# A change to a kernel

A Trainium2 kernel in raw Bass. Each change is traced through the code before it is run; then its result is given, and at the end why.

## The inputs

From the reference program:

~~~python
D_MODEL = 1024
BATCH = 1
SEQ = 512
DEPTH = 2
N_A = DEPTH // 2
N_B = DEPTH - N_A
HEAD_DIM = 64
MEM_LEN = 256
N_MEM_HEADS = 4
MEM_WIDTH = N_MEM_HEADS * HEAD_DIM
MIX_WIDTH = D_MODEL - MEM_WIDTH
CONV_CH = MIX_WIDTH
CONV_WIDTH = 31
N_FOX_HEADS = MIX_WIDTH // HEAD_DIM
D_FF = 2816
FFN_CONV_WIDTH = 3
BLOCK_Q = 128
RMS_EPS = 1e-6
LN_EPS = 1e-5
ROPE_THETA = 10000.0
N_SB_HEADS = D_MODEL // (2 * HEAD_DIM)
N_DSA_HEADS = D_MODEL // (2 * HEAD_DIM)
N_IDX_HEADS = 4
IDX_DIM = 64
DSA_TOPK_MAX = 256
N_DIFF_HEADS = D_MODEL // (2 * HEAD_DIM)
DIFF_DIM = HEAD_DIM
D_FF_2 = ((-(-8 * D_MODEL // 3)) + 255) // 256 * 256
SB_W = N_SB_HEADS * HEAD_DIM
DSA_W = N_DSA_HEADS * HEAD_DIM
EVEN_SPLITS = (SB_W, SB_W, SB_W, DSA_W, HEAD_DIM, HEAD_DIM, N_IDX_HEADS * IDX_DIM, IDX_DIM, N_IDX_HEADS)
EVEN_IN = sum(EVEN_SPLITS)
EVEN_OUT = SB_W + DSA_W
DIFF_W = N_DIFF_HEADS * 2 * DIFF_DIM
N_EVEN = (DEPTH + 1) // 2
N_ODD = DEPTH // 2
ALPHA = (2 * DEPTH) ** 0.25
def setup_inputs(seed=0):
    out = dict(first_inputs(seed))
    for name, value in second_inputs(seed + 1).items():
        if name != "x":
            out[name + "_2"] = value
    return out
def setup_inputs(seed=0):
    import zlib
    import numpy as np
    out = dict(_drawn_inputs(seed))
    spreads = {}
    factors = {'b_glu': 3.468,
     'ln_b': 3.742,
     'g_kv': 2.741,
     'g_mem': 8.0,
     'b_mod_2': 4.014,
     'lam_q1_2': 6.522,
     'lam_k1_2': 5.073,
     'lam_q2_2': 4.9,
     'lam_k2_2': 8.0,
     'subln_g_2': 22.841,
     'b_dw_f': 3.641}
    for name, (base, spread) in spreads.items():
        noise = np.random.default_rng([zlib.crc32(name.encode()), seed]).standard_normal(out[name].shape)
        drawn = base * np.exp(spread * noise) if base else spread * noise
        out[name] = jnp.asarray(drawn.astype(out[name].dtype))
    for name, factor in factors.items():
        out[name] = (out[name] * factor).astype(out[name].dtype)
    return out
~~~

## The kernel

This version passes the check below. Parts that the changes do not touch are left out, as marked.

~~~python
import itertools
import math
from contextlib import ExitStack
import concourse.bass as bass
from concourse import mybir
F32 = mybir.dt.float32
F32R = mybir.dt.float32r
B16 = mybir.dt.bfloat16
I32 = mybir.dt.int32
ACT = mybir.ActivationFunctionType
ALU = mybir.AluOpType
AX = mybir.AxisListType
P = 128
# ... lines 14 to 16 left out
QT = SEQ // P
# ... lines 18 to 26 left out
RING = 6
OUT_BANK = 7
# ... lines 29 to 38 left out
STRIP = 256
# ... lines 40 to 50 left out
def build(nc, a, out):
    ctx = ExitStack()
    with ctx:
# ... lines 54 to 65 left out
        before = sb("before", [P, P])
# ... lines 67 to 83 left out
        eps_rms, eps_ln = small[:, 0:1], small[:, 1:2]
# ... lines 85 to 177 left out
        with ExitStack() as main:
            difQ = sb("difQ", [P, 8, SEQ], F32, main)
            difK = sb("difK", [P, 8, SEQ], F32, main)
            difV = sb("difV", [P, QT, D], F32, main)
            pick_mean = sb("pick_mean", [P, 8, 32], F32, main)
# ... lines 183 to 192 left out
        ps = ctx.enter_context(nc.psum_tensor("ps", [P, 8, SEQ], F32))
        angle = probsT[:, :, :, :].rearrange("p a b n -> p (a b) n")
        ff_tmp = tmpB[:, 2:4, :]
        def col(name, k):
            k = k + row_of[name]
            return cols[:, k:k + 1] if isinstance(k, int) else cols[:, bass.ds(k, 1)]
# ... lines 199 to 228 left out
        bank_read = [Signal("bank_read%d" % b, "pool") for b in range(RING)]
# ... lines 230 to 233 left out
        scaled, normed, gate_ready = Signal("scaled", "dve"), Signal("normed", "dve"), Signal("gate_ready", "dve")
        heads_taken, rows_in = Signal("heads_taken", "act"), Signal("rows_in", "pe")
        summed, sums_in, turned_heads = Signal("summed", "pe"), Signal("sums_in", "pe"), Signal("turned_heads", "pe")
        logits_in, turned_in, value_in = Signal("logits_in", "pe"), Signal("turned_in", "pe"), Signal("value_in", "pe")
# ... lines 238 to 246 left out
        squares, roots, highs = Signal("squares", "act"), Signal("roots", "act"), Signal("highs", "act")
# ... lines 248 to 253 left out
        sums_added, acc_ready, inverted = Signal("sums_added", "dve"), Signal("acc_ready", "dve"), Signal("inverted", "dve")
# ... lines 255 to 365 left out
        class Run:
# ... lines 367 to 389 left out
            def multiply_gated(self, pe, pair, srcH, srcL, gate):
# ... lines 391 to 394 left out
                def high(tile, k):
                    dst, operands = into[tile]
                    pe.matmul(dst, *operands(wH, srcH, k), start=(k == order[0]), stop=False)
# ... lines 398 to 400 left out
                def low(tile, k):
                    dst, operands = into[tile]
                    return pe.matmul(dst, *operands(wH, srcL, k), start=False, stop=(k == order[-1]))
# ... lines 404 to 474 left out
        class Gate:
# ... lines 476 to 478 left out
            def high(self, pe, k):
                if 0 <= k - self.first < self.tiles:
                    pe.wait_ge(self.signal_high.sem, self.high0 + k - self.first + 1)
            def low(self, pe, k):
                if 0 <= k - self.first < self.tiles:
                    pe.wait_ge(self.signal_low.sem, self.low0 + k - self.first + 1)
# ... lines 485 to 819 left out
        class TakeFF(Take):
# ... lines 821 to 832 left out
            def bias(self, s, f):
# ... lines 834 to 858 left out
            def low(self, dve, s):
                dve.wait_ge(ff_high.sem, self.gate.high0 + s + 1)
                dve.tensor_tensor(gL[:, s, :], ff_tmp[:, s % 2, :], gH[:, s, :].bitcast(F32), ALU.subtract).then_inc(ff_low.sem, 1)
            def vector(self, dve):
# ... lines 863 to 865 left out
                for s in range(self.count + 1):
                    u, v = s % 2, (s - 1) % 2
                    if s < self.count:
# ... lines 869 to 871 left out
                        for tile in st.tiles:
                            dve.wait_ge(tile_done.sem, tile.done)
                            last = dve.tensor_tensor(ff_up[:, 2 * u + tile.f, :], ps[:, tile.bank, :], rstd[:, :], ALU.mult)
                            last.then_inc(bank_read[tile.bank].sem, 1)
# ... lines 876 to 901 left out
            def vector_plain(self, dve):
                for s, st in self.numbered():
# ... lines 904 to 907 left out
                    dve.sem_inc(bank_read[gate_in.bank].sem, 1)
                    dve.tensor_tensor(ff_tmp[:, s % 2, :], ps[:, value.bank, :], tmpB[:, s % 2, :], ALU.mult).then_inc(ff_prod.sem, 1)
                    dve.drain().then_inc(bank_read[value.bank].sem, 1)
# ... lines 911 to 923 left out
        def sum_quarters(pe, bank, weight, src, start, stop):
            for g in range(QT):
                last = pe.matmul(ps[GROUP * g:GROUP * g + GROUP, bank, 0:P], weight[:, 0:GROUP], src[:, g * P:g * P + P], start=start, stop=stop)
            return last
        def spread_quarters(pe, bank, src, row=0):
            for g in range(QT):
                r = GROUP * g + row
                last = pe.matmul(ps[:, bank, g * P:g * P + P], ident[:, r:r + 1].broadcast_to([P, P]), src, start=True, stop=True)
            return last
        def keep_busy(pe, bank, count):
            for _ in range(count):
                pe.matmul(ps[:, bank, 0:P], ident[:, :], ident[:, :], start=True, stop=True)
# ... lines 936 to 943 left out
        class LateRoot(Parts):
# ... lines 945 to 955 left out
            def root(self, act):
                fetch_root(act)
                act.wait_ge(summed.sem, self.summed0 + 1)
                act.activation(rstd[:, :], ps[:, 7, :], ACT.Sqrt, bias=eps_rms).then_inc(roots.sem, 1)
                if self.columns:
                    act.wait_ge(summed.sem, self.summed0 + 2)
                    act.activation(rstd_col, ps[:, 6, 0:QT], ACT.Sqrt, bias=eps_rms).then_inc(roots.sem, 1)
            def invert(self, dve):
                dve.wait_ge(roots.sem, self.root0 + 1)
                dve.reciprocal(rstd[:, :], rstd[:, :])
                if self.columns:
                    dve.wait_ge(roots.sem, self.root0 + 2)
                    dve.reciprocal(rstd_col, rstd_col)
                dve.drain().then_inc(inverted.sem, 1)
        class NormParts(Parts):
# ... lines 971 to 981 left out
            def tensor(self, pe):
# ... lines 983 to 988 left out
                if self.bname:
                    for tile in last:
                        pe.wait_ge(bank_read[tile.bank].sem, tile.read)
                        done = sum_quarters(pe, 6, mean_of, xT[:, KD - 2 + tile.f, :], False, tile.f == 1)
                    done.then_inc(summed.sem, 1)
                for tile in last:
                    pe.wait_ge(squares.sem, self.take.square0 + KD - 1 + tile.f)
                    done = sum_quarters(pe, 7, mean_of, tmpA[:, tile.slot, :], False, tile.f == 1)
                done.then_inc(summed.sem, 1)
                if self.bname:
                    pe.wait_ge(means.sem, self.mean0 + 1)
                    pe.wait_ge(squares.sem, self.square0 + 1)
                    spread_quarters(pe, 6, quarter_mean).then_inc(spread_out.sem, 1)
                pe.wait_ge(bank_read[self.following.bank].sem, self.following.free)
                keep_busy(pe, self.following.bank, 4 if self.bname else 6)
                if self.bname:
                    pe.wait_ge(roots.sem, self.root0 + 1)
                else:
                    pe.wait_ge(inverted.sem, self.inverted0 + 1)
                spread_quarters(pe, 7, quarter_inv).then_inc(spread_out.sem, 1)
            def scalar(self, act):
                act.wait_ge(summed.sem, self.summed0 + 1)
                if self.bname:
                    act.activation(quarter_mean, ps[:, 6, 0:P], ACT.Copy).then_inc(means.sem, 1)
                    act.activation(quarter_square, ps[:, 6, 0:P], ACT.Square).then_inc(squares.sem, 1)
                    act.wait_ge(inverted.sem, self.inverted0 + 1)
                    act.activation(quarter_inv, quarter_std, ACT.Sqrt).then_inc(roots.sem, 1)
                else:
                    act.activation(quarter_std, ps[:, 7, 0:P], ACT.Sqrt, bias=eps_rms).then_inc(roots.sem, 1)
                for k in range(KD):
                    act.wait_ge(parts.sem, self.part0 + k + 1)
                    if self.modulated:
                        to_shift = shift_col[:, k:k + 1] if self.bname else mod[:, self.shift + k:self.shift + k + 1]
                        to_scale = mod_plus[:, self.scale + k:self.scale + k + 1]
                        act.activation(hH[:, k, :], xT[:, k, :], ACT.Identity, bias=to_shift, scale=to_scale).then_inc(highs.sem, 1)
                        act.wait_ge(lows.sem, self.gate.low0 + k - 3)
                        act.activation(tmpA[:, k % 4, :], xT[:, k, :], ACT.Identity, bias=to_shift, scale=to_scale).then_inc(plains.sem, 1)
# ... lines 1026 to 1037 left out
            def low(self, dve, k):
                if self.modulated:
                    dve.wait_ge(plains.sem, self.plain0 + k + 1)
                    dve.tensor_tensor(hL[:, k, :], tmpA[:, k % 4, :], hH[:, k, :].bitcast(F32), ALU.subtract).then_inc(lows.sem, 1)
            def vector(self, dve):
                if self.bname:
# ... lines 1044 to 1049 left out
                    dve.wait_ge(squares.sem, self.square0 + 1)
# ... lines 1051 to 1055 left out
                    dve.reciprocal(quarter_std, quarter_var).then_inc(inverted.sem, 1)
                    dve.wait_ge(spread_out.sem, self.spread0 + 1)
                    self.centre(dve, 0)
                else:
                    dve.wait_ge(roots.sem, self.root0 + 1)
                    dve.reciprocal(quarter_inv, quarter_std).then_inc(inverted.sem, 1)
# ... lines 1062 to 1142 left out
        class Pair:
            def __init__(self, q, k, values, out, ready, keys=SEQ, masked=True, row=None, blend=False, folded=False):
# ... lines 1145 to 1147 left out
                self.heads = 1 if blend else 2
        class PairGate:
# ... lines 1150 to 1152 left out
            def high(self, pe, k):
                if k in self.order:
                    pe.wait_ge(highs.sem, self.high0 + self.order.index(k) + 1)
            def low(self, pe, k):
                if k in self.order:
                    pe.wait_ge(lows.sem, self.low0 + self.order.index(k) + 1)
        class Gates(Parts):
            def __init__(self, *gates):
                self.gates, self.gate = gates, self
            def high(self, pe, k):
                for g in self.gates:
                    g.high(pe, k)
            def low(self, pe, k):
                for g in self.gates:
# ... lines 1167 to 1175 stand in the diff
                n = len(self.units)
# ... lines 1177 to 1182 stand in the diff
                                                                                  for s in range(self.slots + 2)] for later in (0, 1, 2, 3)]
                self.logits0, self.max0, self.exp0 = logits_in.reserve(2 * n), max_in.reserve(2 * n), exp_in.reserve(2 * n)
                self.scaled0, self.turned0, self.tact0 = scaled.reserve(n), turned_in.reserve(2 * n), turned_act.reserve(2 * n)
                self.value0 = value_in.reserve(n)
                self.gate = PairGate(pairs) if norm is None else norm.attach(pairs)
                self.taken0 = heads_taken.reserve(len(pairs)) if norm else 0
                self.before = [(bank_read[b], bank_read[b].count) for first in sets for b in (first, first + 1) if b < RING]
                self.last_split, self.last_fill = last_split, fill[-1].strips[-1].tiles[-1] if fill else None
                self.late = late
                self.late_takes = len(set(self.outs)) > 1 and self.norm is None
                self.plan(pace)
            def plan(self, pace):
# ... lines 1195 to 1200 left out
                upto = pace or self.slots
# ... lines 1202 to 1216 left out
            def bank(self, t):
                return self.banks[t]
# ... lines 1219 to 1225 left out
            def logits(self, pe, t):
# ... lines 1227 to 1231 left out
                if not used:
                    for signal, count in self.first_use.get(bank, ()):
                        pe.wait_ge(signal.sem, count)
# ... lines 1235 to 1248 left out
            def turn(self, pe, t):
                n, pair, qt = self.units[t]
                pe.wait_ge(scaled.sem, self.scaled0 + t + 1)
                for hh in range(pair.heads):
                    for k in range(self.seen(t) // P):
                        mm = pe.transpose(ps[:, self.bank(t) + hh, k * P:k * P + P], self.prob(t, hh)[:, k * P:k * P + P], ident[:, :])
                    if t >= self.deep:
                        mm.then_inc(turned_in.sem, 2 // pair.heads)
                if t < self.deep:
                    mm.then_inc(turned_in.sem, 2)
            def value(self, pe, t):
                n, pair, qt = self.units[t]
                pe.wait_ge(turned_act.sem, self.tact0 + 2 * t + 2)
                if t == 0 and self.values_ready:
                    self.values_ready(pe)
                if qt == 0:
                    used = [e for e in range(n) if self.outs[e] == self.outs[n]]
                    if not used:
                        for signal, count in self.first_use.get(self.outs[n], ()):
                            pe.wait_ge(signal.sem, count)
                    elif self.norm is None:
# ... lines 1270 to 1275 stand in the diff
                        lo, rows = (0, P) if pair.blend else (hh * DH, DH)
                        mm = pe.matmul(self.out(n)[lo:lo + rows, qt * P:qt * P + P], pair.values(k, hh),
                                       self.turns[:, t % 2, hh, k * P:k * P + P], start=(k == 0), stop=(k == blocks - 1))
                mm.then_inc(value_in.sem, 1)
            def filling(self, pe):
                for run in self.fill:
                    for st in run.strips:
                        for tile in st.tiles:
                            yield from run.tile_steps(pe, tile, *self.source)
            def tensor(self, pe):
                for signal, count in self.before:
                    pe.wait_ge(signal.sem, count)
# ... lines 1288 to 1303 stand in the diff
                        self.value(pe, t)
                    for _ in range(self.steps[s] - half):
                        next(fill)
                    if self.norm:
                        self.norm.tensor_slot(pe, s)
                    if self.beside:
                        self.beside.tensor_slot(pe, s)
                if self.outs[-2] != OUT_BANK:
                    if self.norm is None:
                        pe.wait_ge(lows.sem, self.gate.low0 + len(self.pairs) - 1)
                    else:
                        pe.wait_ge(heads_taken.sem, self.taken0 + len(self.pairs) - 1)
                if self.beside:
                    self.beside.tensor_rest(pe)
            def copy_turned(self, act, t):
                heads, seen, bank = self.units[t][1].heads, self.seen(t), self.bank(t)
                step = 1 if t >= self.deep else heads
                act.wait_ge(value_in.sem, self.value0 + t - 1)
                for hh in range(0, heads, step):
                    act.wait_ge(turned_in.sem, self.turned0 + 2 * t + 2 * (hh + step) // heads)
                    act.activation(self.turns[:, t % 2, hh:hh + step, 0:seen], ps[:, bank + hh:bank + hh + step, 0:seen], ACT.Copy
                                   ).then_inc(turned_act.sem, 2 * step // heads)
            def scalar(self, act):
                units = len(self.units)
                for s in range(self.slots + 1):
                    done = [self.units[t][0] for t in self.taken_at[s] if self.units[t][2] == QT - 1]
# ... lines 1330 to 1335 left out
                    if s < units:
                        n, pair, qt = self.units[s]
                        seen, bank = self.seen(s), self.bank(s)
                        for hh in range(2):
# ... lines 1340 to 1342 left out
                            act.activation(to, ps[:, bank + hh, 0:seen] if pair.row is None else to, ACT.Exp, bias=neg_max[:, c:c + 1],
                                           scale=1.0 if pair.row is None else -1.0, accum_out=row_sum[:, c:c + 1]).then_inc(exp_in.sem, 1)
# ... lines 1345 to 1358 left out
                    if self.late:
                        self.late.scalar_slot(act, s)
# ... lines 1361 to 1364 left out
            def scale(self, dve, t):
                n, pair, qt = self.units[t]
# ... lines 1367 to 1378 left out
                    dve.tensor_scalar(first, first, inv[:, 0:1], None, ALU.mult)
                    dve.tensor_scalar(second, second, inv[:, 1:2], None, ALU.mult).then_inc(scaled.sem, 1)
            def vector(self, dve):
                units = len(self.units)
                for s in range(self.slots + 1):
# ... lines 1384 to 1389 stand in the diff
                            dve.wait_ge(logits_in.sem, self.logits0 + 2 * s + hh + 1)
                            if pair.row is None:
                                dve.tensor_reduce(m, ps[:, bank + hh, 0:seen], AX.X, ALU.max, negate=True).then_inc(max_in.sem, 1)
                            else:
                                row = chosen[:, qt, 0:seen] if pair.row == "chosen" else pair.row(dve, hh, qt)[:, 0:seen]
                                dve.tensor_tensor_reduce(out=self.prob(s, hh)[:, 0:seen], in0=ps[:, bank + hh, 0:seen], in1=row, scale=-1.0,
                                                         scalar=-LOWEST, op0=ALU.add, op1=ALU.min, accum_out=m).then_inc(max_in.sem, 1)
                    for t in self.scaled_at[s]:
                        if t >= self.deep:
                            self.scale(dve, t)
                    if not self.late_takes:
                        for t in self.taken_at[s]:
                            if self.units[t][2] == QT - 1:
                                self.take_vector(dve, self.units[t][0])
# ... lines 1404 to 1407 left out
                    for tile in self.copies[s - 1] if s else ():
                        if tile is tile.strip.tiles[-1] and (tile is not self.last_fill or self.last_split is None):
                            split_low(dve, tile.strip.n + 2)
                    if self.last_split and s == self.last_split[1]:
                        split_low(dve, self.last_fill.strip.n + 2)
                    for t in self.scaled_at[s]:
                        if t < self.deep:
                            self.scale(dve, t)
                    if self.late_takes and s:
                        for t in self.taken_at[s - 1]:
                            if self.units[t][2] == QT - 1:
                                self.take_vector(dve, self.units[t][0])
                    if self.norm:
                        self.norm.vector_slot(dve, s)
                    if self.late:
                        self.late.vector_slot(dve, s)
# ... lines 1424 to 1427 left out
            def take_scalar(self, act, n):
                act.wait_ge(value_in.sem, self.value0 + QT * n + QT)
                if self.norm is None:
# ... lines 1431 to 1433 left out
            def take_vector(self, dve, n):
                if self.norm is None:
# ... lines 1436 to 1438 left out
        class NormGate(PairGate):
            def __init__(self, norm, pairs):
                super().__init__(pairs)
                self.norm = norm
            def high(self, pe, k):
                if k == 0:
                    pe.wait_ge(normed.sem, self.norm.normed0 + HeadNorm.FIRST)
# ... lines 1446 to 1523 stand in the diff
                    dve.memset(pick_mean[:, :, :], 0.0)
# ... lines 1525 to 1545 stand in the diff
            def load(self, pool):
                pool.wait_ge(gate_ready.sem, self.forget.ready0 + 1)
                pool.dma_start(gate_kept, gate[0:FOX, :]).then_inc(gate_stored, 16)
                pool.wait_ge(gate_stored, 16)
                for p in range(FOX // 2):
                    if p >= 2:
                        pool.wait_ge(max_in.sem, self.mixed.max0 + 8 * (self.first + p - 1))
# ... lines 1553 to 1555 left out
        class Tokens:
            def __init__(self, tiles, arrived, first):
                self.tiles, self.arrived, self.first = tiles, arrived, first
                self.root0, self.normed0 = roots.reserve(len(tiles)), normed.reserve(len(tiles))
            def statistics(self, act, junk):
                for t, (src, to) in enumerate(self.tiles):
# ... lines 1562 to 1565 left out
                    act.activation(tok_std[:, c:c + 1], tok_sum[:, c:c + 1], ACT.Sqrt, bias=eps_rms, scale=1.0 / D).then_inc(roots.sem, 1)
            def scale(self, dve):
                for t, (src, to) in enumerate(self.tiles):
                    c = self.first + t
                    dve.wait_ge(roots.sem, self.root0 + t + 1)
                    dve.reciprocal(tok_inv[:, c:c + 1], tok_std[:, c:c + 1])
                    dve.drain()
                    dve.tensor_scalar(to, src, tok_inv[:, c:c + 1], None, ALU.mult).then_inc(normed.sem, 1)
        GAINS = 2 * KD
        class TokenGate:
# ... lines 1576 to 1579 left out
            def turn(self, pe, k):
                if k == 0:
                    pe.wait_ge(normed.sem, self.tokens.normed0 + QT)
# ... lines 1583 to 1587 left out
            def high(self, pe, k):
                if k == 0:
                    self.turn(pe, 0)
                if k == KD - 2:
                    self.between(pe)
                if k + 1 < KD:
                    self.turn(pe, k + 1)
                pe.wait_ge(highs.sem, self.high0 + k + 1)
            def low(self, pe, k):
                pe.wait_ge(lows.sem, self.low0 + k + 1)
            def take_high(self, act, k):
                act.wait_ge(turned_heads.sem, self.turned0 + k + 1)
                act.activation(hH[:, k, :], ps[:, 6 + k % 2, :], ACT.Copy, scale=col("g_mix", k)).then_inc(highs.sem, 1)
# ... lines 1601 to 1604 left out
        class RawTurn:
# ... lines 1606 to 1608 left out
            def steps(self, pe):
                for k in range(KD):
                    pe.wait_ge(heads_taken.sem, self.taken0 + k - 1)
# ... lines 1612 to 1615 left out
            def take(self, act, k):
                act.wait_ge(turned_heads.sem, self.turned0 + k + 1)
                act.activation(xT[:, k, :], ps[:, 6 + k % 2, :], ACT.Copy).then_inc(heads_taken.sem, 1)
        class MemTurn:
# ... lines 1620 to 1623 left out
            def steps(self, pe):
                pe.wait_ge(normed.sem, self.tokens.normed0 + 2)
                pe.wait_ge(heads_taken.sem, self.raw_turn.taken0 + KD)
# ... lines 1627 to 1646 left out
        class Modulation:
# ... lines 1648 to 1675 left out
            def form(self, pe, p):
                pe.wait_ge(mod_summed.sem, self.summed0 + p + 1)
                pe.wait_ge(mod_taken.sem, self.taken0 + p)
# ... lines 1679 to 1695 left out
            def settle(self, pe, p):
                pe.wait_ge(mod_taken.sem, self.taken0 + p + 1)
            def bias(self, dve):
                dve.wait_ge(mod_taken.sem, self.taken0 + MOD_PARTS)
# ... lines 1700 to 1746 left out
        class Conv:
# ... lines 1748 to 1768 left out
            def bank(self, j):
                return 7 - (j - self.BY_PE[0]) % 2
# ... lines 1771 to 1798 left out
            def begin(self, act, j, glu):
                if j in self.BY_PE:
                    act.wait_ge(taps_summed.sem, self.summed0 + 2 * (j - self.BY_PE[0]) + 2)
                    act.activation(conv_y[:, j, :], ps[:, self.bank(j), :], ACT.Identity, bias=col("b_dw_a", j)).then_inc(conv_begun.sem, 1)
# ... lines 1803 to 1822 left out
        class ConvNorm(Parts):
# ... lines 1824 to 1837 left out
            def square(self, act, j):
                act.wait_ge(convolved.sem, self.conv.done0 + j + 1)
                act.wait_ge(summed.sem, self.summed0 + j - 3)
                act.activation(tmpA[:, j % 4, :], conv_y[:, j, :], ACT.Square).then_inc(squares.sem, 1)
# ... lines 1842 to 1844 left out
            def sum_squares(self, pe, j):
                pe.wait_ge(squares.sem, self.square0 + j + 1)
                self.add_quarters(pe, P, tmpA[:, j % 4, :], j == 0, j == NCONV - 1).then_inc(summed.sem, 1)
            def spread_mean(self, pe):
                pe.wait_ge(self.free[0][0].sem, self.free[0][1])
                pe.wait_ge(means.sem, self.mean0 + 1)
                pe.wait_ge(squares.sem, self.square0 + NCONV + 1)
                spread_quarters(pe, 0, quarter_mean).then_inc(spread_out.sem, 1)
            def spread_root(self, pe):
                pe.wait_ge(self.free[1][0].sem, self.free[1][1])
                pe.wait_ge(roots.sem, self.root0 + 1)
                spread_quarters(pe, 1, quarter_inv).then_inc(spread_out.sem, 1)
            def scalar_means(self, act):
                act.wait_ge(summed.sem, self.summed0 + NCONV)
                act.activation(quarter_square, ps[:, self.SUMS, 0:P], ACT.Square, scale=self.WIDTH).then_inc(squares.sem, 1)
                act.activation(quarter_mean, ps[:, self.SUMS, 0:P], ACT.Copy, scale=self.WIDTH).then_inc(means.sem, 1)
            def scalar(self, act):
                act.wait_ge(inverted.sem, self.inverted0 + 1)
                act.activation(quarter_inv, quarter_std, ACT.Sqrt).then_inc(roots.sem, 1)
                for k in range(NCONV):
                    act.wait_ge(parts.sem, self.part0 + k + 1)
                    act.activation(gH[:, k, :], conv_y[:, k, :], ACT.Silu, bias=col("ln_b", k)).then_inc(highs.sem, 1)
                    act.wait_ge(lows.sem, self.gate.low0 + k - 3)
                    act.activation(tmpB[:, k % 4, :], conv_y[:, k, :], ACT.Silu, bias=col("ln_b", k)).then_inc(plains.sem, 1)
# ... lines 1869 to 1871 left out
            def low(self, dve, k):
                dve.wait_ge(plains.sem, self.plain0 + k + 1)
                dve.tensor_tensor(gL[:, k, :], tmpB[:, k % 4, :], gH[:, k, :].bitcast(F32), ALU.subtract).then_inc(lows.sem, 1)
# ... lines 1875 to 1898 left out
        class ConvGate(Parts):
            def __init__(self, norm, pairs):
                self.norm, self.pairs, self.gate = norm, pairs, self
            def high(self, pe, k):
                if k >= NCONV:
                    if k == NCONV + 1:
                        self.norm.spread_mean(pe)
                    self.pairs.high(pe, k)
                else:
                    self.norm.gate.high(pe, k)
            def low(self, pe, k):
                if k == NCONV:
                    self.norm.spread_root(pe)
                (self.pairs if k >= NCONV else self.norm.gate).low(pe, k)
# ... lines 1913 to 2221 left out
        class Stick(Stage):
            apart = False
            FIRST = {0: 0, 1: 512, 3: 896, 2: 1024}
            PAIRS = 4
# ... lines 2226 to 2235 left out
            def bank(self, i):
                return 7 - i % 2
# ... lines 2238 to 2275 left out
            def values(self, pe, i):
                pe.wait_ge(stick_wt.sem, self.wt0 + 4 * i + 3)
                if i == 0:
                    self.taken(pe, self.runs[2])
                    pe.wait_ge(relus.sem, self.choose.relu0 + len(self.choose.units))
# ... lines 2281 to 2340 left out
        class Output(Stage):
# ... lines 2342 to 2353 left out
            def load(self, pool, mixed):
                pool.wait_ge(value_in.sem, mixed.value0 + len(mixed.units))
# ... lines 2356 to 2360 left out
            def turn(self, pe, n):
                h, t = n // QT, n % QT
                bank, tile = self.blocks[n]
                if tile is not None:
                    pe.wait_ge(bank_read[bank].sem, tile.read)
# ... lines 2366 to 2373 left out
            def tensor(self, pe):
# ... lines 2375 to 2379 left out
                pe.wait_ge(bank_read[self.last_tile.bank].sem, self.last_tile.read)
                sum_quarters(pe, self.MEANS, mean_of, xT[:, KD - 1, :], False, True).then_inc(summed.sem, 1)
                pe.wait_ge(weighted.sem, take.weighted0 + 4)
                self.turn(pe, 0)
                pe.wait_ge(squares.sem, take.square0 + KD)
                sum_quarters(pe, self.STATS, mean_of, tmpA[:, self.last_tile.slot, :], False, True).then_inc(summed.sem, 1)
                for n in range(1, 4):
                    self.turn(pe, n)
                pe.wait_ge(roots.sem, self.root0 + 1)
# ... lines 2389 to 2395 left out
                for n in range(4, KD):
                    if n == KD - 2:
                        pe.wait_ge(means.sem, self.mean0 + 1)
                    if n == KD - 1:
                        pe.wait_ge(inverted.sem, self.inverse0 + 1)
                    self.turn(pe, n)
                    self.correct(pe, n)
            def scalar(self, act):
                act.wait_ge(summed.sem, self.summed0 + 1)
                act.activation(quarter_square, ps[:, self.MEANS, 0:P], ACT.Square).then_inc(squares.sem, 1)
                act.activation(quarter_mean, ps[:, self.MEANS, 0:P], ACT.Copy, scale=row_marks[:, 0:1]).then_inc(means.sem, 1)
                act.wait_ge(variance_in.sem, self.variance0 + 1)
                act.activation(quarter_std, quarter_var, ACT.Sqrt).then_inc(roots.sem, 1)
                act.wait_ge(inverted.sem, self.inverse0 + 1)
# ... lines 2410 to 2414 left out
            def vector(self, dve):
                mixed = accq[:, P:2 * P]
                dve.wait_ge(squares.sem, self.square0 + 1)
# ... lines 2418 to 2422 left out
                dve.wait_ge(roots.sem, self.root0 + 1)
# ... lines 2424 to 2432 left out
                dve.drain().then_inc(inverted.sem, 1)
# ... lines 2434 to 2469 left out
        opening.norm = ConvNorm(opening.conv)
        mem_mixed.before.append((conv_begun, opening.conv.begun0 + NCONV))
        heads = (gH, gL)
        modulation = Modulation()
        def conv_ff(l, residual, last, aside=None):
# ... lines 2475 to 2480 left out
        last = TakeResidual(then="split")
# ... lines 2482 to 2496 left out
        rest = Run("A", 5, KD, lambda s: strip_of(w_b if order[s][0] == "q" else w, order[s][1] * STRIP),
# ... lines 2498 to 2514 left out
        mixed = Mixed([mem_pair(q_mem1[:, p, :], 1, p, 6 + p, made(ahead, 0, p)) for p in range(2)] + [fox_pair(p) for p in range(6)],
                      (3, 5), (rest,), pace=22, values_ready=fox_values_ready, deep=24, deep_sets=(0, 3, 5),
                      outs=[2, OUT_BANK] * 4, first_use={b: [(bank_read[e], bank_read[e].count) for e in late]
                                                         for b, late in ((0, (0, 1)), (2, (2,)))},
                      last_split=(23, 24), late=forget.take)
# ... lines 2520 to 2523 left out
        last = TakeResidual(then="squares")
# ... lines 2525 to 2553 left out
        mixed = Mixed([sparse_pair(p) for p in range(4)], (1, 3, 5), values_ready=sparse_values_ready, deep=0, deep_sets=(1, 3, 5),
                      outs=[0, OUT_BANK, 0, OUT_BANK], first_use={5: [(lows, stick.gate.low0 + stick.PAIRS)]})
        mixed.before.append((stick_wt, stick.wt0 + 4 * stick.PAIRS))
        residual, last = TakeResidual(modulate(0, 2), "sums"), TakeResidual(modulate(0, 5), "sums")
        Products(Gates(stick.gate, mixed.gate), Run("A", 4, KD, plain(a["w_out_even_2"][0]), residual), source=heads)
# ... lines 2559 to 2562 left out
        def dif_take(first):
            return TakeRope(lambda s, f: (difK if f else difQ)[:, first + s, :], lambda f: 1.0 if f else SCALE)
# ... lines 2565 to 2568 left out
        rest = Run("A", 6, KD, strip_pairs(2), dif_take(2))
# ... lines 2570 to 2577 left out
        def dif_pair(p):
            run, s = (ahead, p) if p < 2 else (rest, p - 2)
            return Pair(difQ[:, p, :], difK[:, p, :], lambda k, hh: difV[:, k, p * P:p * P + P], p,
                        both(made(run, s, 0), made(run, s, 1)), row=dif_row(p), blend=True, folded=True)
        def dif_values_ready(pe):
# ... lines 2583 to 2590 stand in the diff
        Products(Gates(mixed.gate), Run("A", 4, KD, plain(a["w_out_odd_2"][0]), residual, lead=3), source=heads)
        gated_ff(1, residual, last)
        output = Output(last)
        vector_loads, first_vector_loads = [], []
        for name, v in vectors:
# ... lines 2596 to 2620 left out
        def _(pool):
# ... lines 2622 to 2653 left out
            pool.wait_ge(value_in.sem, fox_mixed.value0 + len(fox_mixed.units))
            pool.wait_ge(max_in.sem, fox_mixed.max0 + 2 * len(fox_mixed.units))
# ... lines 2656 to 2708 left out
~~~

## The check

Each version is built for the chip and then run in the instruction-level simulator with its race detector on. The run must end, and the outputs must be finite and agree with the reference within bounds. A version can fail by a data race, a semaphore race, a deadlock, NaN or inf, wrong values, a read of memory that it has not written, or a refusal by the build. The simulator fills memory that was never written with NaN and refuses most reads of bytes that still belong to an earlier tile. The race detector takes semaphore waits and drains, with what follows from them, as order. Queue order serves between TensorE's matmuls and transposes, except in the row-tile case below; on another engine it does not order a compute instruction's write after an earlier compute instruction's read, whatever the distance. It also counts as data races, when nothing orders them, two engines on one PSUM bank and 32-partition quadrant, reads included; two matmuls from different row tiles of one tiling mode into one bank and quadrant; and two Pool instructions in which different Q7 cores both read or both write the same 16 partitions, the cores being counted from each operand's start partition. A wait on an engine's compute instruction covers its earlier compute instructions. Most reads of SBUF or PSUM bytes last written under another tensor's name are refused, padding included.

## Change 1, to the kernel above

~~~diff
--- before.py
+++ after.py
@@ -1167,9 +1167,8 @@
                     g.low(pe, k)
         class Mixed(Stage):
             def __init__(self, pairs, sets, fill=(), pace=None, values_ready=None, apart=False, source=(hH, hL), norm=None, beside=None, probs=tmpB, turns=probsT,
-                         busy=(), busy_bank=0, deep=None, deep_sets=None, outs=None, first_use=(), last_split=None, late=None):
+                         deep=None, deep_sets=None, outs=None, first_use=(), last_split=None, late=None):
                 super().__init__()
-                self.busy, self.busy_bank = dict(busy), busy_bank
                 self.pairs, self.sets, self.fill, self.apart, self.source = pairs, sets, fill, apart, source
                 self.values_ready, self.norm, self.beside, self.probs, self.turns = values_ready, norm, beside, probs, turns
                 self.units = [(n, pair, qt) for n, pair in enumerate(pairs) for qt in range(QT)]
@@ -1177,6 +1176,7 @@
                 self.deep, self.outs, self.first_use = n if deep is None else deep, outs or [OUT_BANK] * len(pairs), dict(first_use)
                 self.banks = [(sets if t < self.deep else deep_sets)[t % len(sets if t < self.deep else deep_sets)] for t in range(n)]
                 self.buffers = list(sets) + [b for b in deep_sets or () if b not in sets]
+                self.third = next((t for t in range(n) if self.buffers.index(self.banks[t]) == 2), n)
                 lags = [1 if t >= self.deep else 0 for t in range(n)]
                 self.slots = n + 3 + lags[-1]
                 self.scaled_at, self.turned_at, self.valued_at, self.taken_at = [[[t for t in range(n) if t + later + lags[t] == s]
@@ -1270,6 +1270,8 @@
                         pe.wait_ge(lows.sem, self.gate.low0 + used[-1] + 1)
                     else:
                         pe.wait_ge(heads_taken.sem, self.taken0 + used[-1] + 1)
+                    if self.norm is not None:
+                        self.norm.rows_gone(pe, n)
                 blocks = self.seen(t) // P
                 for k in range(blocks):
                     for hh in range(pair.heads):
@@ -1288,16 +1290,10 @@
                 fill, units = self.filling(pe), len(self.units)
                 for s in range(self.slots):
                     half = -(-self.steps[s] // 2)
-                    logits_wait, turns_wait = self.busy.get(s, (0, 0))
-                    if s in self.busy and self.norm:
-                        signal, count = self.norm.free[1]
-                        pe.wait_ge(signal.sem, count)
-                    keep_busy(pe, self.busy_bank, logits_wait)
                     if s < units:
                         self.logits(pe, s)
                     for _ in range(half):
                         next(fill)
-                    keep_busy(pe, self.busy_bank, turns_wait)
                     for t in self.turned_at[s]:
                         self.turn(pe, t)
                     for t in self.valued_at[s]:
@@ -1384,6 +1380,8 @@
                     if s < units:
                         n, pair, qt = self.units[s]
                         seen, bank = self.seen(s), self.bank(s)
+                        if self.norm and s == self.third:
+                            dve.drain()
                         for hh in range(2):
                             c = self.mine(s) + hh
                             m = neg_max[:, c:c + 1]
@@ -1446,78 +1444,75 @@
                 if k == 1:
                     self.norm.mean(pe, 1)
                 if k == HeadNorm.FIRST:
-                    self.norm.spread(pe, HeadNorm.FIRST)
+                    for n in self.norm.heads[1]:
+                        self.norm.spread(pe, n)
                 super().high(pe, k)
         class HeadNorm:
-            FIRST, SPREAD, LOWS = 6, 5, 3
+            FIRST, MEAN, SPREAD, LOW, LAST = 5, 22, (25, 26, 27, 28, 29), (30, 31, 32, 33, 34), 35
+            MEAN_BANK, ROWS_BANK = (2, 6), (2, 2, OUT_BANK, OUT_BANK, OUT_BANK, 4, 5, OUT_BANK)
+            AFTER_HEAD, BEFORE_HEAD = {2: 5}, {6: 2, 7: 5}
             def attach(self, pairs):
                 n = len(pairs)
                 self.square0, self.mean0, self.root0 = squares.reserve(n), summed.reserve(2), roots.reserve(2)
                 self.inverse0, self.spread0, self.normed0 = inverted.reserve(2), rows_in.reserve(n), normed.reserve(n)
                 self.taken0 = heads_taken.count
                 self.heads = [range(0, self.FIRST), range(self.FIRST, n)]
-                self.units = QT * n
-                self.free = [(bank_read[b], bank_read[b].count) for b in range(2)]
                 self.gate = NormGate(self, pairs)
                 return self.gate
-            def bank(self, n):
-                return 0 if n < self.FIRST else 13 - n
             def quarters(self, batch):
                 return (acc, accq)[batch][:, 0:P]
             def mean(self, pe, batch):
-                if batch == 0:
-                    for signal, count in self.free:
-                        pe.wait_ge(signal.sem, count)
                 heads = self.heads[batch]
+                pe.wait_ge(squares.sem, self.square0 + heads[-1] + 1)
                 for n in heads:
-                    pe.wait_ge(squares.sem, self.square0 + n + 1)
-                    last = sum_quarters(pe, (0, 6)[batch], pick_mean[:, n, :], difK[:, n, :], n == heads[0], n == heads[-1])
+                    last = sum_quarters(pe, self.MEAN_BANK[batch], pick_mean[:, n, :], difK[:, n, :], n == heads[0], n == heads[-1])
                 last.then_inc(summed.sem, 1)
-            def spread(self, pe, first):
-                for n in (first,) if first < self.FIRST else (first, first + 1):
-                    batch = 0 if n < self.FIRST else 1
-                    pe.wait_ge(inverted.sem, self.inverse0 + batch + 1)
-                    pe.wait_ge(normed.sem, self.normed0 + (n if n < self.FIRST else n - 1))
-                    spread_quarters(pe, self.bank(n), self.quarters(batch), n).then_inc(rows_in.sem, 1)
+            def spread(self, pe, n):
+                pe.wait_ge(inverted.sem, self.inverse0 + (0 if n < self.FIRST else 1) + 1)
+                if n < self.FIRST:
+                    pe.wait_ge(normed.sem, self.normed0 + n)
+                if n in self.AFTER_HEAD:
+                    pe.wait_ge(heads_taken.sem, self.taken0 + self.AFTER_HEAD[n] + 1)
+                spread_quarters(pe, self.ROWS_BANK[n], self.quarters(0 if n < self.FIRST else 1), n).then_inc(rows_in.sem, 1)
+            def rows_gone(self, pe, n):
+                if n in self.BEFORE_HEAD:
+                    pe.wait_ge(normed.sem, self.normed0 + self.BEFORE_HEAD[n])
             def tensor_slot(self, pe, s):
-                after = s - QT * self.FIRST
-                if after == 2:
+                if s == self.MEAN:
                     self.mean(pe, 0)
-                if 0 <= after - self.SPREAD < self.FIRST:
-                    self.spread(pe, after - self.SPREAD)
+                if s in self.SPREAD:
+                    self.spread(pe, self.SPREAD.index(s))
             def take_scalar(self, act, n, product):
                 act.activation(difQ[:, n, :], product, ACT.Copy).then_inc(heads_taken.sem, 1)
                 act.drain()
                 act.activation(difK[:, n, :], difQ[:, n, :], ACT.Square).then_inc(squares.sem, 1)
             def root(self, act, batch):
                 act.wait_ge(summed.sem, self.mean0 + batch + 1)
-                act.activation(self.quarters(batch), ps[:, (0, 6)[batch], 0:P], ACT.Sqrt, bias=eps_ln).then_inc(roots.sem, 1)
+                act.activation(self.quarters(batch), ps[:, self.MEAN_BANK[batch], 0:P], ACT.Sqrt, bias=eps_ln).then_inc(roots.sem, 1)
             def high(self, act, n):
                 act.wait_ge(normed.sem, self.normed0 + n + 1)
                 act.activation(gH[:, n, :], difK[:, n, :], ACT.Copy).then_inc(highs.sem, 1)
             def scalar_slot(self, act, s):
-                after = s - QT * self.FIRST
-                if after == 3:
+                if s == self.MEAN + 1:
                     self.root(act, 0)
-                if 0 <= after - self.SPREAD < self.FIRST:
-                    self.high(act, after - self.SPREAD)
-                if after == 11:
+                if s in self.SPREAD:
+                    self.high(act, self.SPREAD.index(s))
+                if s == self.LAST:
                     self.root(act, 1)
-                    self.high(act, 6)
-                    self.high(act, 7)
+                    for n in self.heads[1]:
+                        self.high(act, n)
             def invert(self, dve, batch):
                 dve.wait_ge(roots.sem, self.root0 + batch + 1)
                 dve.reciprocal(self.quarters(batch), self.quarters(batch)).then_inc(inverted.sem, 1)
             def normalise(self, dve, n):
                 dve.wait_ge(heads_taken.sem, self.taken0 + n + 1)
                 dve.wait_ge(rows_in.sem, self.spread0 + n + 1)
-                dve.scalar_tensor_tensor(difK[:, n, :], difQ[:, n, :], col("subln", 0), ps[:, self.bank(n), :], ALU.mult, ALU.mult
+                dve.scalar_tensor_tensor(difK[:, n, :], difQ[:, n, :], col("subln", 0), ps[:, self.ROWS_BANK[n], :], ALU.mult, ALU.mult
                                          ).then_inc(normed.sem, 1)
             def low(self, dve, n):
                 dve.wait_ge(highs.sem, self.gate.high0 + n + 1)
                 dve.tensor_tensor(gL[:, n, :], difK[:, n, :], gH[:, n, :].bitcast(F32), ALU.subtract).then_inc(lows.sem, 1)
             def vector_slot(self, dve, s):
-                after = s - QT * self.FIRST
                 if s == 0:
                     g = col("subln", 0)
                     dve.tensor_scalar(g, g, 1.0 - LAMBDA_INIT, None, ALU.mult)
@@ -1525,21 +1520,18 @@
                     dve.drain()
                     for n in range(8):
                         dve.memset(pick_mean[:, n, n:n + 1], 1.0 / P)
-                if after == 4:
+                if s == self.MEAN + 2:
                     self.invert(dve, 0)
-                n = after - self.SPREAD
-                if 0 <= n < self.FIRST:
-                    self.normalise(dve, n)
-                if 0 < n <= self.LOWS:
-                    self.low(dve, n - 1)
-                if after == 11:
-                    for n in range(self.LOWS, self.FIRST):
+                if s in self.SPREAD:
+                    self.normalise(dve, self.SPREAD.index(s))
+                if s in self.LOW:
+                    self.low(dve, self.LOW.index(s))
+                if s == self.LAST:
+                    self.invert(dve, 1)
+                    for n in self.heads[1]:
+                        self.normalise(dve, n)
+                    for n in self.heads[1]:
                         self.low(dve, n)
-                    self.invert(dve, 1)
-                    self.normalise(dve, 6)
-                    self.normalise(dve, 7)
-                    self.low(dve, 6)
-                    self.low(dve, 7)
         class GateRows:
             def __init__(self, forget, mixed, first):
                 self.forget, self.mixed, self.first = forget, mixed, first
@@ -2583,8 +2575,9 @@
             for st in dif_values.strips:
                 for tile in st.tiles:
                     dif_values.take.ready(pe, tile)
-        mixed = Mixed([dif_pair(p) for p in range(8)], (3, 5), (rest,), pace=24, values_ready=dif_values_ready, norm=HeadNorm(), busy={**{s: (3, 2) for s in range(26, 32)}, 32: (0, 8)}, busy_bank=1,
-                      outs=[2, OUT_BANK] * 4, first_use={2: [(bank_read[2], bank_read[2].count)]}, last_split=(35, 35))
+        mixed = Mixed([dif_pair(p) for p in range(8)], (3, 5), (rest,), pace=24, values_ready=dif_values_ready, norm=HeadNorm(), deep=24, deep_sets=(3, 5, 0),
+                      outs=[2, OUT_BANK] * 4, first_use={b: [(bank_read[e], bank_read[e].count) for e in late] for b, late in ((0, (0, 1)), (2, (2,)))},
+                      last_split=(35, 35))
         use_banks(*range(RING))
         dif_mixed = mixed
         residual, last = TakeResidual(modulate(1, 2), "sums"), TakeLast(modulate(1, 5), ("ln_ffn_g", KD))
~~~

### Trace

**1. The hunks, in order.**
- `Mixed.__init__` loses `busy` and `busy_bank`. It gains `self.third`, the first unit whose bank is the third entry of `self.buffers`.
- `value` calls `rows_gone(pe, n)` at `qt == 0` when a norm exists (signal `normed`).
- `tensor` loses two `keep_busy` calls on bank 1 and a wait on `norm.free[1]`.
- `vector` gains `dve.drain()` at slot `third`.
- `NormGate.high` spreads heads 5, 6 and 7 at k = 5.
- `HeadNorm`: the first batch is five heads, means go to banks 2 and 6, rows to banks (2, 2, 7, 7, 7, 4, 5, 7), with fixed slots.
- The differential `Mixed` takes `deep=24`, `deep_sets=(3, 5, 0)` and `first_use` for banks 0 and 2.

**2. Units, banks and slots.** There are 8 × 4 = 32 units. Units 0 to 23 alternate banks 3 and 5. From 24 the index is t % 3: 24→3, 25→5, 26→0, 27→3, 28→5, 29→0, 30→3, 31→5. So `buffers` = [3, 5, 0] and `third` = 26. Slots are 32 + 3 + 1 = 36. Deep units have lag 1: scaled at t+1, turned at t+2, valued at t+3, taken at t+4. Head 4 is taken in slot 22, head 5 (t = 23, no lag) in 26, head 6 in 31 and head 7 in 35. The ACT and DVE loops run s = 0 to 36, so `LAST = 35` is reached.

**3. Removed waits on banks 0 and 1.** The removed `free` waits protected fill data in those banks. Does the new user wait? Unit 26 is the first on bank 0, so `if not used:` waits on `bank_read[0]` and `bank_read[1]` at the counts taken when `mixed` was built, after `rest`. Could that stall? The old code waited on bank 1's count at the start of slot 26, before `logits(26)`, so that count is reachable there. Bank 0's old wait stood later, at the end of slot 26. Pace 24 puts the fill in slots 0 to 23, and the fox stage makes both waits with pace 22. The exact take slots are left out; two slots of margin remain.

**4. Third buffer.** The body of `prob` is left out, so its bytes cannot be named. The fox and sparse stages also use three buffers. The first writer in a `row` pair is DVE's `tensor_tensor_reduce` into `prob(26, hh)`. The added drain finishes earlier DVE reads, and the following `logits_in` wait covers PE work before unit 26. Unit 29 rewrites the buffer in slot 29 after waiting for its logits, which PE issues after `turn(26)` in slot 28. That order holds.

**5. Deep units with one blended head.** `pair.heads` is 1. `turn` increments `turned_in` by `2 // 1` = 2 once. `copy_turned` has step 1 and waits for `turned0 + 2t + 2`, then adds 2 to `turned_act`; `value` waits for `tact0 + 2t + 2`. The counts match. For `turns[:, t % 2]`, copy 24 waits for `value0 + 23`, meaning value(22) has finished. `turn(24)` in slot 26 needs the scaling DVE does in slot 25.

**6. Batch 0 mean.** PE at the end of slot 22 waits for `square0 + 5`. ACT's square for head 4 follows its copy out of bank 2, so bank 2 is free; head 5 accumulates in bank 7. That take needs value_in 20, issued in PE slot 21. `sum_quarters` starts and stops over heads 0 to 4. ACT roots from bank 2 in slot 23, and DVE inverts in slot 24. `spread(0)` in slot 25 waits on `inverted`, which follows `roots` and therefore ACT's read. No PE-against-ACT collision remains.

**7. Rows of heads 0 to 4.**
- Bank 2: spread 0 (slot 25), spread 1 (slot 26, after normed 1). Head 6 starts there with unit 24 in slot 27, and `rows_gone` waits for normed 2, produced by DVE slot 26.
- Bank 7: spread 2 in slot 27 waits for heads_taken 6, signalled by ACT's head 5 take in slot 26. Spreads 3 and 4 wait for the previous normalise. Head 7 starts with unit 28 in slot 31 and waits for normed 5 from slot 29.

Is there a cycle? DVE slot 26 needs logits 26 and spread 1, both in PE slot 26. PE slot 27 needs only ACT copy 24 and DVE slot 26. ACT's `high(1)` may wait in slot 26, but PE's `spread(1)` does not depend on a later ACT action. Each wait points to an equal or earlier slot.

**8. Head 7 moved to slot 35.** `root(act, 1)` also runs there and waits for `mean(1)`, which needs head 7's square. If ACT took head 7 after the norm's slot, this would deadlock. The `done` list is formed at the top of the slot, but the taking lines are left out. `self.norm.take_scalar` is not deferred by `late_takes`, which is false with a norm; the printed DVE counterpart takes early under the same flag. The risk is recorded, not established.

**9. Tail on DVE.** `low(0)` to `low(4)` now run in slots 30 to 34, before `invert(1)`; `split_low` at 35 also precedes `vector_slot`. PE's k = 0 needs normed 5 and high 0, both done, so it reaches k = 1 and issues `mean(1)` into bank 6. ACT roots, DVE inverts. At k = 5 PE spreads 5, 6 and 7, DVE normalises and ACT makes the highs that k = 5 awaits. DVE waits for all three highs only after all normalises. The cycle is absent.

**10. Banks 4 and 5 in the tail.** They belong to the ring that the output run uses after `use_banks(*range(RING))`. Could an open partial sum sit there at k = 5? A group of tiles is open in `multiply_gated`; its size and the meaning of `lead=3` are left out. Four or fewer leading tiles from bank 0 leave 4 and 5 free; six would be overwritten by `start=True`, since the Trainium skill's PSUM page says such a matmul clears the bits of its bank and quadrants and overwrites. Nothing printed shows six. Later tiles there come after high(7), hence after DVE's reads. Earlier attention reads are behind the squares wait of `mean(1)`.

**11. Other bytes.** `pick_mean` is ready from DVE slot 0, behind the scaled waits. `difK` squares are overwritten only after `rows_in`, hence after PE's mean reads. `acc` and `accq` keep their roles. DVE reads one PSUM operand in `normalise`, which the PSUM page allows. Removed names `bank`, `free` and `units` have no remaining printed reader on `HeadNorm`.

**12. Weighing.** No printed line produces a fault. The riskiest accesses are the rows in banks 4 and 5 while the output products are open (unseen group size), then ACT's order in slot 35. The reuse of banks 2 and 7 by heads 6 and 7 is closed by `pe.wait_ge(normed.sem, self.normed0 + self.BEFORE_HEAD[n])`, and the third buffer by the new drain. The forecast is a pass.

Verdict before the run: it passes the check (chance of passing: 73 in 100).

### Result

The version passed the check. It also gave the right result on a Trainium2 chip.

## Why change 1 passed

A near version failed with a data race:

~~~text
PsumBankConflict: PSUM bank conflict (core 0): PE WRITE(ps) and the earlier Activation READ(ps) both use PSUM bank 2, partitions 0-31, and nothing orders them: the earlier instruction is Activation instruction #1217 and engine PE is only synchronized with Activation instructions through #1216.
Prior Instruction I-16873 : ACT Activation wait:S[value_in]>=92 out=[dt.float32@difQ_set+2048:[[4096, 128], [1, 512]]] in=[dt.float32@ps_set+1024:[[4096, 128], [1, 512]], 0, 1, 0] func=ActivationFunctionType.Copy  update:S[heads_taken]++1
[cut]
~~~

From that version to this one:

~~~diff
--- before.py
+++ after.py
@@ -1177,4 +1177,5 @@
                 self.banks = [(sets if t < self.deep else deep_sets)[t % len(sets if t < self.deep else deep_sets)] for t in range(n)]
                 self.buffers = list(sets) + [b for b in deep_sets or () if b not in sets]
+                self.third = next((t for t in range(n) if self.buffers.index(self.banks[t]) == 2), n)
                 lags = [1 if t >= self.deep else 0 for t in range(n)]
                 self.slots = n + 3 + lags[-1]
@@ -1380,4 +1381,6 @@
                         n, pair, qt = self.units[s]
                         seen, bank = self.seen(s), self.bank(s)
+                        if self.norm and s == self.third:
+                            dve.drain()
                         for hh in range(2):
                             c = self.mine(s) + hh
@@ -1461,6 +1464,6 @@
             def mean(self, pe, batch):
                 heads = self.heads[batch]
+                pe.wait_ge(squares.sem, self.square0 + heads[-1] + 1)
                 for n in heads:
-                    pe.wait_ge(squares.sem, self.square0 + n + 1)
                     last = sum_quarters(pe, self.MEAN_BANK[batch], pick_mean[:, n, :], difK[:, n, :], n == heads[0], n == heads[-1])
                 last.then_inc(summed.sem, 1)
~~~

The easiest place to break is bank 2 at slot 22. `MEAN_BANK` puts the first mean there, and `outs=[2, OUT_BANK] * 4` has just put head 4 there. `take_scalar` reads that bank on ACT.

The line that holds is `pe.wait_ge(squares.sem, self.square0 + heads[-1] + 1)` ahead of the loop. With `heads[-1]` = 4 it waits for five squares. Head 4's Square follows its Copy and an `act.drain()`, so by the check's rule that a wait on an engine's compute instruction covers its earlier compute instructions, the read is finished before PE's first write.

The near version waited inside the loop for `self.square0 + n + 1`. Its n = 0 matmul needed only head 0's square, so PE could write bank 2 while ACT still read head 4. The message shows that ACT read: `difQ_set+2048` is 4 × 512, head 4, and `ps_set+1024` is bank 2. PE was synchronized only through #1216, and the read is #1217. The PE write is not printed by id; it is likely the first mean matmul, on partitions 0-31.

The rule comes from the check and the message; the PSUM page says the same collision between two engines on one bank and quadrant raises a hardware error on the chip. The near version on a chip: not run.

The trace in hindsight. Step 6 decided it, for the real reason: PE waits for `square0 + 5`, and head 4's square follows its copy out of bank 2.

Step 7 is false where it says "PE slot 27 needs only ACT copy 24 and DVE slot 26". `spread(2)` in that slot also waits for six `heads_taken`, signalled by ACT's head 5 take in slot 26, as the same step says earlier. No cycle follows.

Steps 3, 4, 8 and 10 rested on left-out lines: the fill's take slots, `prob`, ACT's taking order and the open tiles of the output run. The pass settles these for the simulator. It does not show that the drain credited in steps 4 and 12 was needed.

To carry over. When a reduction over several heads is moved into a PSUM bank that one head's result still occupies, check that the wait before its first matmul covers the last reader of that bank, and not only the first head's input.
